# A change to a kernel

A Trainium2 kernel in Tile. Each change is traced through the code before it is run; then its result is given, and at the end why.

## The inputs

From the reference program:

~~~python
D_MODEL = 1024
BATCH = 1
SEQ = 128
DEPTH = 2
DEC_BATCH = 1
DEC_SEQ = 256
PAST_LEN = 128
GRID_W = 64
HEAD_DIM = 64
SCALE = HEAD_DIM ** -0.5
Q_BLOCK = 128
A_HEADS = 8
A_KV_HEADS = 2
A_WINDOW = 128
A_BLOCK = 128
A_Q = A_HEADS * HEAD_DIM
A_KV = A_KV_HEADS * HEAD_DIM
A_COLS = A_Q + 2 * A_KV
B_HEADS = 8
B_W = B_HEADS * HEAD_DIM
B_COLS = 3 * B_W
NA_ROWS = 8
NA_COLS = 16
NA_COL_BLOCK = 16
NA_COL_SPAN = NA_COL_BLOCK + NA_COLS
C_HEADS = 8
C_WIDTH = C_HEADS * HEAD_DIM
DECAY_RANK = 64
ICLR_RANK = 64
GATE_RANK = 128
C_COLS = 3 * C_WIDTH + 2 * DECAY_RANK + 2 * ICLR_RANK + GATE_RANK
SHIFT_WIDTH = 3
GN_EPS = 64e-5
GATE_COLS = 3 * D_MODEL
IN_COLS = A_COLS + B_COLS + C_COLS + GATE_COLS
D_FF = 2816
N_MOD = 9
ROPE_BASE = 10000.0
LN_EPS = 1e-5
NEG_INF = -1e30
ALPHA = (2 * DEPTH) ** 0.25
BETA = (8 * DEPTH) ** -0.25
kernel_name = 'hybrid_dit_window_natten_rwkv7_step'
~~~

The reference program's inputs, by name, type and shape:

~~~text
x_prompt: float32 [1, 128, 1024]
x_sample: float32 [1, 256, 1024]
cache_attn_k: float32 [1, 2, 128, 2, 64]
cache_attn_v: float32 [1, 2, 128, 2, 64]
cache_na_k: float32 [1, 2, 128, 8, 64]
cache_na_v: float32 [1, 2, 128, 8, 64]
state_rwkv: float32 [1, 2, 2, 8, 64, 64]
c: float32 [1, 1024]
c_ctx: float32 [1024]
w_ada: float32 [2, 1024, 9216]
b_ada: float32 [2, 9216]
ffn1_w_in: float32 [2, 1024, 5632]
ffn1_w_out: float32 [2, 2816, 1024]
ffn2_w_in: float32 [2, 1024, 5632]
ffn2_w_out: float32 [2, 2816, 1024]
w_in: float32 [2, 1024, 7296]
w_shift: float32 [2, 3, 1920]
attn_sink: float32 [2, 8]
na_rpb: float32 [2, 8, 15, 31]
decay_w0: float32 [2, 2, 512]
decay_up: float32 [2, 2, 64, 512]
iclr_a0: float32 [2, 2, 512]
iclr_up: float32 [2, 2, 64, 512]
gate_up: float32 [2, 128, 512]
k_k: float32 [2, 512]
k_a: float32 [2, 512]
r_k: float32 [2, 8, 64]
gn_g: float32 [2, 512]
gn_b: float32 [2, 512]
proj_a: float32 [2, 512, 1024]
proj_b: float32 [2, 512, 1024]
proj_c: float32 [2, 512, 1024]
w_out: float32 [2, 1024, 1024]
ln_g: float32 [2, 3, 1024]
ln_b: float32 [2, 3, 1024]
~~~

## The kernel

This version passes the check below. Parts that the changes do not touch are left out, as marked.

~~~python
# ... lines 1 to 4 stand in the diff
from concourse import mybir
F32 = mybir.dt.float32
F32R = mybir.dt.float32r
AF = mybir.ActivationFunctionType
ALU = mybir.AluOpType
AX = mybir.AxisListType
P = 128
D = 1024
NTOK = 384
NCTX = 128
NLAT = 256
KD = D // P
FF = 2816
NF = FF // P
DEPTH = 2
HD = 64
# ... lines 21 to 24 left out
UNIT = 8
CH = 64
NCH = NTOK // CH
NCC, NCL = NCTX // CH, NLAT // CH
NU = 2 * NCH
STREAMS = ((0, NCTX), (NCTX, NTOK))
GRID_W = 64
# ... lines 32 to 37 left out
def _cols(start):
    return np.arange(start, start + P)
def _a_q_cols(m):
    return np.concatenate([np.arange(HD) + A_Q0 + HD * m, np.arange(HD) + A_Q0 + HD * (m + 4)])
C_ORDER = [C_W, C_A, C_G] + [C_K + P * i for i in range(4)] + [C_R + P * i for i in range(4)] + [C_V + P * i for i in range(4)]
CONST_COLS = {}
def _consts():
    groups = ([], [])
    def add(name, a, g=0):
        parts = groups[g]
        a = np.asarray(a, np.float32)
        full = np.zeros((P, a.shape[1]), np.float32)
        full[: a.shape[0]] = a
        CONST_COLS[name] = (sum(p.shape[1] for p in parts), a.shape[1])
        parts.append(full)
    p = np.arange(P)
    add("ident", np.eye(P))
    add("id2", np.concatenate([np.eye(HD), np.eye(HD)], 0))
# ... lines 56 to 72 stand in the diff
        asel[32 * g, 0] = 1.0
        asel[32 * g + 1, 1] = 1.0
    add("asel", asel)
    rot = np.zeros((P, P))
    for e in range(2):
        for i in range(32):
            rot[HD * e + 32 + i, HD * e + i] = -1.0
            rot[HD * e + i, HD * e + 32 + i] = 1.0
    add("rot", rot, 1)
    t = np.arange(NLAT)
    inv = (10000.0 ** (-np.arange(16, dtype=np.float32) / 16)).astype(np.float32)
    ang = np.concatenate([(t // GRID_W).astype(np.float32)[:, None] * inv, (t % GRID_W).astype(np.float32)[:, None] * inv], 1)
    ang = ang.astype(np.float32).T
    add("cos", np.tile(np.cos(ang), (4, 1)), 1)
    add("sin", np.tile(np.sin(ang), (4, 1)), 1)
    s = np.arange(CH)
    incl = (s[:, None] <= s[None, :]).astype(np.float32)
    strict = (s[:, None] < s[None, :]).astype(np.float32)
    add("gmask", np.tile(np.concatenate([incl, strict], 1), (2, 1)))
    c = np.arange(P)
# ... lines 93 to 97 left out
    kc = np.arange(NLAT) % GRID_W
# ... lines 99 to 102 left out
    for b in range(2):
        mb = (lane >= 16 * b) & (lane < 16 * b + NU)
# ... lines 105 to 109 left out
    add("one65", np.tile(np.arange(NCH * (CH + 1)) % (CH + 1) == CH, (P, 1)))
    add("leps", np.full((P, 1), LN_EPS))
    add("geps", np.full((P, 1), GN_EPS))
# ... lines 113 to 117 left out
def _vec_layout():
    off = 0
    for name, n in (
        ("b_ada", 72), ("ln_g", 24), ("ln_b", 24), ("w_shift", 45), ("decay_w0", 8), ("iclr_a0", 8),
        ("k_k", 4), ("k_a", 4), ("r_k", 4), ("gn_g", 4), ("gn_b", 4),
# ... lines 123 to 128 left out
WS_SHAPE = (WS_UNITS, P, UNIT * P)
def _layout(inp):
# ... lines 131 to 133 left out
    out["xt"] = np.ascontiguousarray(x.T.reshape(KD, P, NTOK).transpose(1, 0, 2))
# ... lines 135 to 168 left out
def _weights(inp, order):
# ... lines 170 to 174 left out
    for i, (name, l, k, c) in enumerate(order):
        rows = arows[P * k : P * k + P] if name == "proj_a" else np.arange(P * k, P * k + P)
        cols = _a_q_cols(c[1]) if isinstance(c, tuple) else slice(c, c + P)
# ... lines 178 to 196 left out
def trunk(tc, I, O, order, taps=None, stop=None):
# ... lines 198 to 200 left out
    V, S, G, T = nc.vector, nc.scalar, nc.gpsimd, nc.tensor
# ... lines 202 to 204 left out
    ring = es.enter_context(tc.tile_pool(name="ring", bufs=2))
# ... lines 206 to 208 left out
    G.dma_start(out=con, in_=I["consts"])
    conA = [None]
    def C(name, rows=P):
        o, n = CONST_COLS[name]
        src = conA[0] if name in ("rot", "cos", "sin", "maska", "maskb") else con
        return src[:rows, o : o + n]
    def ps(tag, bufs, name="ps"):
# ... lines 216 to 218 left out
    def atp(name="at"):
        return ps("at", 3, name)
    def rwp(name="rw"):
        return ps("rw", 2, name)
    class Stream:
# ... lines 224 to 233 left out
        def fetch(self):
            raw = ring.tile([P, UNIT * P], F32, tag="raw", bufs=3, name="raw")
            nc.sync.dma_start(out=raw, in_=I["ws"][self.unit])
            self.unit += 1
            hi = ring.tile([P, UNIT * P], F32R, tag="hi", bufs=2, name="hi")
            lo = ring.tile([P, UNIT * P], F32R, tag="lo", bufs=2, name="lo")
# ... lines 240 to 246 left out
        for k, ((wh, wl), (xh, xl)) in enumerate(zip(chunks, xs)):
# ... lines 248 to 250 left out
    def split(dst_h, dst_l, src, lo_eng):
        S.activation(out=dst_h, in_=src, func=AF.Copy)
        lo_eng.tensor_tensor(out=dst_l, in0=src, in1=dst_h.bitcast(F32), op=ALU.subtract)
    cc = cpool.tile([P, KD, 2], F32, name="cc")
    G.dma_start(out=cc, in_=I["cc"])
    cs = cpool.tile([P, KD, 32], F32, name="cs")
    V.memset(cs, 0.0)
    S.activation(out=cs[:, :, 0:2], in_=cc, func=AF.Silu)
# ... lines 259 to 261 left out
        G.dma_start(out=v, in_=I["vec"][l])
        vecs[l] = v
        mods[l] = lpool.tile([P, 72, 2], F32, tag="mods", bufs=2, name=f"mods{l}")
    def vcol(l, name):
        o, n = VEC[name]
        return vecs[l][:, o : o + n]
    def ada(pool, l, g):
# ... lines 269 to 275 left out
        S.activation(out=ev, in_=pa[:, :256], func=AF.Copy)
        pm = rwp("adam")
# ... lines 278 to 280 left out
        V.tensor_tensor(out=mods[l][:, 2 * g : 2 * g + 2, :], in0=pm[:, :4].rearrange("p (a b) -> p a b", b=2), in1=b, op=ALU.add)
# ... lines 282 to 290 left out
    class Norm:
# ... lines 292 to 301 left out
        def add(self, c, po):
            pool = self.pool
            y = ax[c]
            for s, (a, b) in enumerate(STREAMS):
                V.scalar_tensor_tensor(out=y[:, a:b], in0=po[:, a:b], scalar=self.gate[:, c, s : s + 1], in1=y[:, a:b], op0=ALU.mult, op1=ALU.add)
            self.y[c] = y
            if c == 1:
                self.sa = pool.tile([P, NTOK], F32, name="sa")
                G.tensor_tensor(out=self.sa, in0=self.y[0], in1=y, op=ALU.add)
            elif c in (2, 3):
                G.tensor_tensor(out=self.sa, in0=self.sa, in1=y, op=ALU.add)
            if c == 3:
                pm = atp("pilot")
                T.matmul(pm[:, :NTOK], C("ones"), self.sa, start=True, stop=True)
                self.mu = pool.tile([P, NTOK], F32, name="mu")
                S.activation(out=self.mu, in_=pm[:, :NTOK], func=AF.Copy, scale=1.0 / 512)
                for i in range(4):
                    self.center(i, G)
            elif c > 3:
                self.center(c, V)
        def center(self, c, eng):
# ... lines 323 to 325 left out
            sq = pool.tile([P, NTOK], F32, tag="sq", bufs=2, name="sq")
# ... lines 327 to 336 left out
        def finish(self):
# ... lines 338 to 355 left out
                V.tensor_scalar(out=dg[:, 0, b * P : (b + 1) * P], in0=C("ident"), scalar1=rs[:, b : b + 1], scalar2=None, op0=ALU.mult)
                G.tensor_scalar(out=dg[:, 1, b * P : (b + 1) * P], in0=C("ident"), scalar1=nd[:, b : b + 1], scalar2=None, op0=ALU.mult)
            pr, pn = atp("pr"), atp("pn")
# ... lines 359 to 361 left out
            if self.nxt is not None:
# ... lines 363 to 367 left out
                gg = lg[:, j * KD : (j + 1) * KD].unsqueeze(2).to_broadcast([P, KD, 2])
# ... lines 369 to 389 left out
    def ffn(l, name, j, gate_i, nxt, fill):
        with ExitStack() as st:
            pool = st.enter_context(tc.tile_pool(name=f"ffn{l}{j}", bufs=1))
            adap = st.enter_context(tc.tile_pool(name=f"ada{l}{j}", bufs=1))
            xs = []
            for i in range(NF):
                if fill and i >= 2:
                    ada(adap, *fill.pop(0))
                pa, pg = mmp("pa"), mmp("pg")
# ... lines 399 to 416 left out
    def mixer(l, nxt):
# ... lines 418 to 421 left out
        with ExitStack() as st:
            keep = st.enter_context(tc.tile_pool(name=f"keep{l}", bufs=1))
            w = {}
            oa, ob = [], []
            with tc.tile_pool(name=f"att{l}", bufs=1) as pool:
# ... lines 427 to 434 left out
            oc = []
            with tc.tile_pool(name=f"rw{l}", bufs=1) as pool:
# ... lines 437 to 452 left out
        with tc.tile_pool(name=f"mo{l}", bufs=1) as pool:
            xs = []
# ... lines 455 to 466 left out
    def gate(l, i, m, th):
        pz = mmp("pz")
        mm3(pz[:, :NTOK], stream.take("w_in", l, G_0 + D * i + P * m, KD), hs)
        S.activation(out=th, in_=pz[:, :NTOK], func=AF.Tanh, scale=0.5)
        V.tensor_scalar(out=th, in0=th, scalar1=0.5, scalar2=0.5, op0=ALU.mult, op1=ALU.add)
    def gate_tile(keep):
        return keep.tile([P, NTOK], F32, tag="gate", bufs=2, name="gt")
# ... lines 474 to 476 left out
        V.tensor_tensor(out=th, in0=th, in1=pp[:, :NTOK], op=ALU.mult)
# ... lines 478 to 490 left out
    def mixer_fill(l, keep, pool, w, ob, gcd):
# ... lines 492 to 494 left out
        for m in range(KD):
            th = gate_tile(keep)
# ... lines 497 to 502 left out
        for m in range(KD):
            th = gate_tile(keep)
# ... lines 505 to 507 left out
    def softmax_t(pool, views, nk, sinks, pts):
        n = len(views)
        nm = pool.tile([P, n], F32, tag="nm", bufs=3, name="nm")
# ... lines 511 to 516 left out
        V.tensor_scalar(out=nm, in0=nm, scalar1=-1.0, scalar2=None, op0=ALU.mult)
# ... lines 518 to 528 left out
        for i in range(n):
            pt = rwp("pt")
# ... lines 531 to 533 left out
    def token_major(pool, src, tag):
        pt = rwp("vt")
# ... lines 536 to 538 left out
        S.activation(out=vt, in_=pt[:, :NTOK].rearrange("p (b q) -> p b q", q=P), func=AF.Copy)
        return vt
    def half(e):
        return slice(HD * e, HD * e + HD)
# ... lines 543 to 546 left out
        S.activation(out=kh[a], in_=src[a], func=AF.Copy)
        V.tensor_tensor(out=kl[a], in0=src[a], in1=kh[a].bitcast(F32), op=ALU.subtract)
        S.activation(out=kh[b], in_=src[a], func=AF.Copy)
# ... lines 550 to 554 left out
        S.activation(out=q[a], in_=src[a], func=AF.Copy)
        V.tensor_tensor(out=q[b], in0=src[a], in1=q[a].bitcast(F32), op=ALU.subtract)
        return q
    def heads_pair(pool, q_ctx, q_lat, k_ctx, kst, vt, v_cache, bias, sinks, keep, name, backward=False):
        po = atp("po")
        scs = []
        for e in range(2):
            sc = atp("sc")
# ... lines 563 to 568 left out
        for e in range(2):
# ... lines 570 to 580 left out
            for b in range(3):
                vv = vt[:, 1 + b, r] if b < 2 else v_cache[:, r]
                T.matmul(po[r, P:NTOK], vv, ptl[:, :, b, :], start=(b == 0), stop=(b == 2))
        oh = keep.tile([P, NTOK], F32R, tag=f"{name}h", name=f"{name}h")
        ol = keep.tile([P, NTOK], F32R, tag=f"{name}l", name=f"{name}l")
        for a, b in STREAMS:
            src = po[:, a:b]
            if backward and a:
                src = src[:, ::-1]
# ... lines 590 to 595 left out
        V.tensor_tensor(out=t, in0=pr[:, :NLAT], in1=C("sin"), op=ALU.mult)
        G.tensor_tensor(out=dst, in0=src[:, NCTX:], in1=C("cos"), op=ALU.mult)
        V.tensor_tensor(out=dst, in0=dst, in1=t, op=ALU.add)
    def attention_gen(l, pool, keep, oa, ob):
        sink = pool.tile([P, 8], F32, name="sink")
        G.dma_start(out=sink, in_=I["sink"][l].unsqueeze(0).to_broadcast([P, 8]))
        cv = pool.tile([P, P], F32, name="cva")
        G.dma_start(out=cv, in_=I["cva"][l])
        kr = pool.tile([P, NTOK], F32, tag="kr", bufs=1, name="kr")
        G.dma_start(out=kr[:, NLAT:], in_=I["cka"][l])
        pz = mmp("pk")
        mm3(pz[:, :NTOK], stream.take("w_in", l, A_K0, KD), hs)
        kx = pool.tile([P, NTOK], F32, name="kx")
        S.activation(out=kx, in_=pz[:, :NTOK], func=AF.Copy)
        G.dma_start(out=O["o_ka"][l], in_=kx[:, :NCTX])
        pz = mmp("pv")
        mm3(pz[:, :NTOK], stream.take("w_in", l, A_V0, KD), hs)
        vx = pool.tile([P, NTOK], F32, tag="vx", bufs=1, name="vx")
        S.activation(out=vx, in_=pz[:, :NTOK], func=AF.Copy)
        G.dma_start(out=O["o_va"][l], in_=vx[:, :NCTX])
# ... lines 616 to 618 left out
        for m in range(4):
            pz = mmp("pq")
            mm3(pz[:, :NTOK], stream.take("w_in", l, ("aq", m), KD), hs)
            qx = pool.tile([P, NTOK], F32, tag="qx", bufs=2, name="qx")
            S.activation(out=qx, in_=pz[:, :NTOK], func=AF.Copy, scale=0.125)
            qr = pool.tile([P, NLAT], F32, tag="qr", bufs=2, name="qr")
            rope(pool, qx, qr)
            def bias(sl, e, t):
                a = P if t == 0 else 0
                V.tensor_tensor(out=sl[:, a : a + P], in0=sl[:, a : a + P], in1=C("maska")[:, t * P : (t + 1) * P], op=ALU.add)
            oa.append(heads_pair(pool, qx[:, :NCTX], qr, kx[:, :NCTX], kst, vt, cv, bias, sink[:, m : m + 5 : 4], keep, f"o{m}"))
            yield
        cvb = pool.tile([P, 4, P], F32, name="cvb")
        G.dma_start(out=cvb, in_=I["cvb"][l].rearrange("p (a b) -> p a b", b=P))
        for m in range(4):
            bm = pool.tile([P, 2, 2, 4, GRID_W], F32, tag="bm", bufs=1, name="bm")
            for e in range(2):
                for t in range(2):
                    for p in range(2):
                        row = 3 - (2 * t + p)
                        off = ((l * 8 + 2 * m + e) * 15 + 7 - row) * 31 + 15 - (GRID_W - 1)
                        src = bass.AP(tensor=I["rpb"].tensor, offset=off, ap=[[1, GRID_W], [31, 4], [1, GRID_W]])
                        G.dma_start(out=bm[GRID_W * p : GRID_W * (p + 1), t, e], in_=src)
            bv = bm.rearrange("p t e r c -> p (t e) (r c)")
            G.tensor_tensor(out=bv, in0=bv, in1=C("maskb").unsqueeze(1).to_broadcast([P, 4, NLAT]), op=ALU.add)
            kr = pool.tile([P, NTOK], F32, tag="kr", bufs=1, name="krb")
            G.dma_start(out=kr[:, NLAT:], in_=I["ckb"][l][:, m])
            pz = mmp("pkb")
            mm3(pz[:, :NTOK], stream.take("w_in", l, B_K0 + P * m, KD), hs)
            kc = pool.tile([P, NCTX], F32, tag="kc", bufs=2, name="kc")
            S.activation(out=kc, in_=pz[:, :NCTX], func=AF.Copy)
            S.activation(out=kr[:, :NLAT], in_=pz[:, NCTX:NTOK], func=AF.Copy)
            G.dma_start(out=O["o_kb"][l, m], in_=kc)
            kst = [key_stack(pool, kr, e, 2) for e in range(2)]
            pz = mmp("pvb")
            mm3(pz[:, :NTOK], stream.take("w_in", l, B_V0 + P * m, KD), hs)
            vx = pool.tile([P, NTOK], F32, tag="vx", bufs=1, name="vxb")
            S.activation(out=vx, in_=pz[:, :NTOK], func=AF.Copy)
            G.dma_start(out=O["o_vb"][l, m], in_=vx[:, :NCTX])
            vt = token_major(pool, vx, "vt")
            pz = mmp("pqb")
            mm3(pz[:, :NTOK], stream.take("w_in", l, B_Q0 + P * m, KD), hs)
            qx = pool.tile([P, NTOK], F32, tag="qx", bufs=2, name="qxb")
            S.activation(out=qx[:, :NCTX], in_=pz[:, :NCTX], func=AF.Copy, scale=0.125)
            S.activation(out=qx[:, NCTX:], in_=pz[:, NCTX:NTOK][:, ::-1], func=AF.Copy, scale=0.125)
            def bias(sl, e, t, bv=bv):
                V.tensor_tensor(out=sl[:, :NLAT], in0=sl[:, :NLAT], in1=bv[:, 2 * t + e, :], op=ALU.add)
            ob.append(heads_pair(pool, qx[:, :NCTX], qx[:, NCTX:], kc, kst, vt, cvb[:, m], bias, None, keep, f"o{m}", True))
            yield
    C_INDEX = {n: i for i, n in enumerate(["tw", "al", "gl"] + [f"{x}{i}" for x in "krv" for i in range(4)])}
    def conv_gen(l, keep, pool, w, names):
        wsh = vcol(l, "w_shift")
        for nm in names:
# ... lines 672 to 684 stand in the diff
            elif nm == "gl":
                S.activation(out=o, in_=o, func=AF.Tanh, scale=0.5)
                V.tensor_scalar(out=o, in0=o, scalar1=0.5, scalar2=0.5, op0=ALU.mult, op1=ALU.add)
            elif nm == "k3":
                pss = rwp("kss")
# ... lines 690 to 698 stand in the diff
                ka = keep.tile([P, 2, 4], F32, name="ka2")
                V.tensor_scalar(out=ka[:, 0], in0=vcol(l, "k_a"), scalar1=0.5, scalar2=None, op0=ALU.mult)
                V.tensor_scalar(out=ka[:, 1], in0=vcol(l, "k_a"), scalar1=-0.5, scalar2=1.0, op0=ALU.mult, op1=ALU.add)
                w["ka"] = ka
                hb = keep.tile([P, 2, 8], F32, name="hb")
                V.tensor_scalar(out=hb[:, 0], in0=vcol(l, "decay_w0"), scalar1=0.5, scalar2=None, op0=ALU.mult)
# ... lines 705 to 715 stand in the diff
        a, b = chunk_ids(d, j)
        if not both:
            return t[:, b : b + 1]
        if a < b:
            return t[:, a : b + 1 : b - a]
        return t[:, a : (b - 1 if b else None) : b - a]
    def quad(d, h):
# ... lines 723 to 787 stand in the diff
            wq, wi = prods
            lat, ctx = (slice(NCC, NCH), slice(0, NCC)) if d == 0 else (slice(0, NCL), slice(NCL, NCH))
            G.tensor_copy(pcs[:, d, 0, 0:NCC], wq[:, ctx, 0])
            G.tensor_copy(pcs[:, d, 1, :], wq[:, lat, 0])
            kd = pool.tile([P, NTOK], F32, tag="kd", bufs=2, name="kd")
            V.tensor_scalar(out=kd, in0=ta, scalar1=w["ka"][:, 0, p : p + 1], scalar2=w["ka"][:, 1, p : p + 1], op0=ALU.mult, op1=ALU.add)
            G.tensor_tensor(out=kd, in0=kd, in1=rev(k, d), op=ALU.mult)
# ... lines 795 to 800 stand in the diff
            if d:
# ... lines 802 to 828 stand in the diff
        V.tensor_copy(t16[:, 1, 0:1], l16[:, 1, 0:1])
        for i in range(2, 16):
# ... lines 831 to 876 stand in the diff
        for u in range(NU):
            for d in range(2):
                for h in range(2):
                    q = quad(d, h)
                    rmm(pz[q, 16 * u : 16 * u + 16], z1[q, u, :], xt[q, u, 32 * h + 16 : 32 * h + 32], start=True, stop=True)
                q = quad(d, 0)
                rmm(pz[q, 16 * (NU + u) : 16 * (NU + u) + 16], xt[q, u, 0:32], z1[q, u, 0:16], start=True, stop=True)
        pzv = pz[:, : 2 * NU * 16].rearrange("p (x c t) -> p x c t", x=2, t=16)
        for d in range(2):
            q = quad(d, 0)
            V.scalar_tensor_tensor(out=yr[q, 0:NU, 0:16], in0=pzv[q, 1], scalar=C("mh")[q], in1=yr[q, 0:NU, 0:16], op0=ALU.mult, op1=ALU.add)
        for h in range(2):
            o = xt[:, 0:NU, 32 * h + 16 : 32 * h + 32]
# ... lines 890 to 899 stand in the diff
        yield 2.0
        pz = atp("pz4")
        for u in range(NU):
            for d in range(2):
                rmm(pz[quad(d, 0), 32 * u : 32 * u + 32], z2[quad(d, 1), u, :], xt[quad(d, 1), u, 32:], start=True, stop=True)
        for d in range(2):
            q = quad(d, 0)
            S.activation(out=xt[q, 0:NU, 32:], in_=pz[q, : NU * 32].rearrange("p (c t) -> p c t", t=32), func=AF.Copy)
        yield 2.0
        for u0 in (0, 4, 8):
            p3 = atp("p3")
            for u in range(4):
                for d in range(2):
                    rmm(p3[half(d), u * P : (u + 1) * P], xt[half(d), u0 + u, :], atq[half(d), u0 + u, :], start=True, stop=True)
            pv = p3.rearrange("p (c t) -> p c t", t=P)
            V.tensor_copy(atq[:, u0 : u0 + 4, 0:HD], pv[:, :, 0:HD])
# ... lines 916 to 932 stand in the diff
                V.tensor_tensor(out=rp[:, d, c0 : c0 + n, :], in0=mv[:, :, HD:], in1=arc[:, 0, c0 : c0 + n, d, :], op=ALU.add)
            yield 0.5
        for nm, dst in (("pn", nt), ("py", yt)):
            for d in range(2):
                pn = atp(nm)
# ... lines 938 to 955 stand in the diff
            yv = pv[:, 256:512].rearrange("p (d s t) -> p d s t", d=2, s=2)
            jobs = [(d, s, chunk_ids(d, j)[s]) for d in range(2) for s in range(lo, 2)]
            if j < NCL - 1:
                for d, s, c in jobs:
                    for e in range(2):
                        rmm(sv[half(e), d, s], mt[half(e), d, c, :], sp[half(e), d, s], start=True, stop=True)
            for d, s, c in jobs:
                for e in range(2):
                    rmm(yv[half(e), d, s], sp[half(e), d, s], rp[half(e), d, c, :], start=True, stop=True)
            nst = None
            if j < NCL - 1:
                nst = pool.tile([P, 2, 2, HD], F32, tag="state", bufs=2, name="state")
                for d in range(2):
                    V.tensor_tensor(out=nst[:, d, lo:2], in0=sv[:, d, lo:2], in1=idx_slice(nt[:, d], d, j, lo == 0), op=ALU.add)
                    if j == 0:
                        G.tensor_copy(nst[:, d, 0], nt[:, d, chunk_ids(d, 0)[0], :])
            for d in range(2):
                ys = idx_slice(yt[:, d], d, j, lo == 0)
                V.tensor_tensor(out=ys, in0=yv[:, d, lo:2], in1=ys, op=ALU.add)
# ... lines 975 to 1015 stand in the diff
            xt = []
            for c in range(KD):
                t = pool.tile([P, NTOK], F32, name=f"xt{c}")
                G.dma_start(out=t, in_=I["xt"][:, c])
                xt.append(t)
            for g in range(8):
                ada(pool, 0, g)
            for c in range(KD):
                h = pool.tile([P, NTOK], F32, tag="h0", bufs=2, name="h0")
                g1 = pool.tile([P, 2], F32, tag="g10", bufs=2, name="g10")
                V.tensor_scalar(out=g1, in0=mods[0][:, KD + c, :], scalar1=1.0, scalar2=None, op0=ALU.add)
                for s, (a, b) in enumerate(STREAMS):
                    S.activation(out=h[:, a:b], in_=xt[c][:, a:b], func=AF.Identity, scale=g1[:, s : s + 1], bias=mod(0, 0, c, s))
                split(hh[c], hl[c], h, V)
                G.tensor_scalar(out=ax[c], in0=xt[c], scalar1=ALPHA, scalar2=None, op0=ALU.mult)
# ... lines 1031 to 1043 left out
def kernel(**inputs):
    import concourse.bacc as _bacc
    from concourse.bass_utils import run_bass_kernel_spmd as _run
    arrays = _layout(inputs)
    nc = _bacc.Bacc("TRN2", target_bir_lowering=False, num_devices=1)
    I = {n: nc.dram_tensor(n, a.shape, mybir.dt.from_np(a.dtype), kind="ExternalInput").ap() for n, a in arrays.items()}
    I["ws"] = nc.dram_tensor("ws", WS_SHAPE, F32, kind="ExternalInput").ap()
    O = {n: nc.dram_tensor(n, s, F32, kind="ExternalOutput").ap() for n, s in OUT_SHAPES.items()}
    order = []
    with tile.TileContext(nc) as tc:
        trunk(tc, I, O, order)
# ... lines 1055 to 1057 left out
~~~

## The check

Each version is built for the chip and then run in the instruction-level simulator with its race detector on. The run must end, and the outputs must be finite and agree with the reference within bounds. A version can fail by a data race, a semaphore race, a deadlock, NaN or inf, wrong values, a read of memory that it has not written, or a refusal by the build. The simulator fills memory that was never written with NaN and refuses most reads of bytes that still belong to an earlier tile. Tile gives a tile its slot at its first write; tiles of one tag take their slots in the order in which the code first writes them, while other ready work may be reordered; a deadlock over slots is found when the kernel is built. The race detector takes semaphore waits and drains, with what follows from them, as order. Queue order serves between TensorE's matmuls and transposes, except in the row-tile case below; on another engine it does not order a compute instruction's write after an earlier compute instruction's read, whatever the distance. It also counts as data races, when nothing orders them, two engines on one PSUM bank and 32-partition quadrant, reads included; two matmuls from different row tiles of one tiling mode into one bank and quadrant; and two Pool instructions in which different Q7 cores both read or both write the same 16 partitions, the cores being counted from each operand's start partition. A wait on an engine's compute instruction covers its earlier compute instructions. Most reads of SBUF or PSUM bytes last written under another tensor's name are refused, padding included.

## Change 1, to the kernel above

~~~diff
--- before.py
+++ after.py
@@ -1,4 +1,5 @@
 from contextlib import ExitStack
+from itertools import chain
 import numpy as np
 import concourse.bass as bass
 import concourse.tile as tile
@@ -56,17 +57,7 @@
     add("ones", np.ones((P, P)))
     add("cen", np.eye(P) - (p[:, None] // HD == p[None, :] // HD) / HD)
     add("blk", (p[:, None] // HD == p[None, :] // HD).astype(np.float32))
-    sel = np.zeros((P, 4, 8))
-    for j in range(4):
-        for e in range(2):
-            sel[HD * e : HD * e + HD, j, 2 * j + e] = 1.0
-    add("sel8", sel.reshape(P, 32))
-    add("selm", sel.reshape(P, 32) / HD)
-    ex = np.zeros((8, 4, P))
-    for j in range(4):
-        for e in range(2):
-            ex[2 * j + e, j, HD * e : HD * e + HD] = 1.0
-    add("exp8", ex.reshape(8, 512))
+    add("sel", (p[:, None] // HD == np.arange(2)[None, :]))
     add("invd", np.full((P, 1), 1.0 / D))
     asel = np.zeros((P, 2))
     for g in range(4):
@@ -672,13 +663,11 @@
             i = C_INDEX[nm]
             pz = mmp("pc")
             mm3(pz[:, :NTOK], stream.take("w_in", l, C_ORDER[i], KD), hs)
-            z = pool.tile([P, NTOK], F32, tag="z", bufs=2, name="z")
-            S.activation(out=z, in_=pz[:, :NTOK], func=AF.Copy)
             o = keep.tile([P, NTOK], F32, tag=("r" if nm[0] == "r" else nm), bufs=(2 if nm[0] == "r" else 1), name=nm)
             S.activation(out=o, in_=pz[:, :NTOK], func=AF.Copy, scale=wsh[:, 3 * i + 1 : 3 * i + 2])
             for a, b in STREAMS:
-                V.scalar_tensor_tensor(out=o[:, a + 1 : b], in0=z[:, a : b - 1], scalar=wsh[:, 3 * i : 3 * i + 1], in1=o[:, a + 1 : b], op0=ALU.mult, op1=ALU.add)
-                V.scalar_tensor_tensor(out=o[:, a : b - 1], in0=z[:, a + 1 : b], scalar=wsh[:, 3 * i + 2 : 3 * i + 3], in1=o[:, a : b - 1], op0=ALU.mult, op1=ALU.add)
+                V.scalar_tensor_tensor(out=o[:, a + 1 : b], in0=pz[:, a : b - 1], scalar=wsh[:, 3 * i : 3 * i + 1], in1=o[:, a + 1 : b], op0=ALU.mult, op1=ALU.add)
+                V.scalar_tensor_tensor(out=o[:, a : b - 1], in0=pz[:, a + 1 : b], scalar=wsh[:, 3 * i + 2 : 3 * i + 3], in1=o[:, a : b - 1], op0=ALU.mult, op1=ALU.add)
             w[nm] = o
             if nm == "tw":
                 S.activation(out=o, in_=o, func=AF.Tanh)
@@ -690,9 +679,9 @@
                 for p in range(4):
                     sq = pool.tile([P, NTOK], F32, tag="z", bufs=2, name="ksq")
                     S.activation(out=sq, in_=w[f"k{p}"], func=AF.Square, scale=vcol(l, "k_k")[:, p : p + 1])
-                    T.matmul(pss[0:8, :NTOK], C("sel8")[:, 8 * p : 8 * p + 8], sq, start=(p == 0), stop=(p == 3))
-                rn = keep.tile([8, NTOK], F32, name="rn")
-                S.activation(out=rn, in_=pss[0:8, :NTOK], func=AF.Sqrt)
+                    head_sums(pss[:, 6 * p : 6 * p + 6], sq)
+                rn = keep.tile([P, 4, 6], F32, name="rn")
+                S.activation(out=rn, in_=pss[:, 0:24].rearrange("p (a b) -> p a b", b=6), func=AF.Sqrt)
                 V.tensor_scalar(out=rn, in0=rn, scalar1=1e-12, scalar2=None, op0=ALU.max)
                 V.reciprocal(rn, rn)
                 w["rn"] = rn
@@ -705,11 +694,23 @@
                 V.tensor_scalar(out=hb[:, 1], in0=vcol(l, "iclr_a0"), scalar1=0.5, scalar2=None, op0=ALU.mult)
                 w["hb"] = hb
             yield 3.9
+    def head_sums(out, sq):
+        for b in range(3):
+            T.matmul(out[:, 2 * b : 2 * b + 2], sq[:, b * P : (b + 1) * P], C("sel"), start=True, stop=True)
+    def head_spread(pool, rn):
+        rb = pool.tile([P, 3, 2, HD], F32, tag="rb", bufs=1, name="rb")
+        V.tensor_copy(rb, rn.rearrange("p (b e) -> p b e", e=2).unsqueeze(3).to_broadcast([P, 3, 2, HD]))
+        pe = rwp("spread")
+        for b in range(3):
+            rtr(pe[:, b * P : (b + 1) * P], rb[:, b].rearrange("p e f -> p (e f)"))
+        return pe[:, :NTOK]
     def rev(ap, d):
         return ap[:, ::-1] if d else ap
     rw_last = [None]
     def rmm(*a, **k):
         rw_last[0] = T.matmul(*a, **k)
+    def rtr(out, src):
+        rw_last[0] = T.transpose(out, src, C("ident"))
     def chunk_ids(d, j):
         return (j, NCC + j) if d == 0 else (NCL + j, j)
     def idx_slice(t, d, j, both):
@@ -723,65 +724,72 @@
         return slice(HD * d + 32 * h, HD * d + 32 * h + 32)
     def rwkv_gen(l, pool, keep, w, oc):
         gt = pool.tile([P, 2 * NU + 4, 3 * CH], F32, name="gt")
-        V.memset(gt[:, 2 * NU :, 2 * CH :], 0.0)
-        t16 = pool.tile([P, 16, 16], F32, name="t16")
-        V.memset(t16, 0.0)
-        V.memset(t16.rearrange("p a b -> p (a b)")[:, 0:256:17], 1.0)
-        z1 = pool.tile([P, NU, 32], F32, name="z1")
-        V.memset(z1, 0.0)
+        end = gt[:, 2 * NU :].rearrange("p u x -> p (u x)")
+        V.memset(end, 0.0)
+        V.memset(end[:, 0:256:17], 1.0)
+        t16 = end[:, 0:256].rearrange("p (a b) -> p a b", b=16)
+        z1 = end[:, 256 : 256 + 32 * NU].rearrange("p (u t) -> p u t", t=32)
+        fix = (gt, t16, z1)
+        xs = [{} for _ in range(4)]
+        yield from rwkv_prepare(l, 0, w, pool, xs[0])
         for p in range(4):
-            yield from rwkv_pair(l, p, w, pool, gt, t16, z1)
-        yield from rwkv_out(l, w, pool, keep, oc)
-    def rwkv_pair(l, p, w, pool, gt, t16, z1):
-        id2 = C("id2")
+            side = []
+            if p:
+                side.append(rwkv_scan(l, p - 1, w, pool, keep, oc, xs[p - 1]))
+            if p < 3:
+                side.append(rwkv_prepare(l, p + 1, w, pool, xs[p + 1]))
+            side = chain(*side)
+            for cost in rwkv_chunks(l, p, w, pool, fix, xs[p]):
+                yield cost
+                b = next(side, None)
+                if b is not None:
+                    yield b
+            yield from side
+        yield from rwkv_scan(l, 3, w, pool, keep, oc, xs[3])
+    def gd(gt, d):
+        return gt[:, NU * d : NU * d + NU]
+    def ec(t):
+        return t.rearrange("p (e c) n -> p c e n", e=2)
+    def ch(t):
+        return t.rearrange("p (c t) -> p c t", t=CH)
+    def rwkv_prepare(l, p, w, pool, x):
         k, r, v = (w[f"{n}{p}"] for n in ("k", "r", "v"))
         cols = slice(p * P, (p + 1) * P)
-        def gd(d):
-            return gt[:, NU * d : NU * d + NU]
-        def ec(t):
-            return t.rearrange("p (e c) n -> p c e n", e=2)
-        def ch(t):
-            return t.rearrange("p (c t) -> p c t", t=CH)
-        wl = pool.tile([P, 2, P], F32, tag="wl", bufs=2, name="wl")
+        wl = pool.tile([P, 2, P], F32, tag="wl", bufs=1, name="wl")
         G.dma_start(out=wl[:, 0], in_=I["dup_w"][l][:, cols])
         G.dma_start(out=wl[:, 1], in_=I["dup_a"][l][:, cols])
-        st0 = pool.tile([P, 2, HD], F32, tag="st0", bufs=1, name="st0")
+        x["st0"] = st0 = pool.tile([P, 2, HD], F32, tag="st0", bufs=2, name="st0")
         G.dma_start(out=st0, in_=I["st0"][l][:, p])
         nkk = pool.tile([P, NTOK], F32, tag="nkk", bufs=1, name="nkk")
-        V.tensor_scalar(out=nkk, in0=k, scalar1=vcol(l, "k_k")[:, p : p + 1], scalar2=None, op0=ALU.mult)
-        pe = rwp("kex")
-        rmm(pe[:, :NTOK], C("exp8", 8)[:, cols], w["rn"], start=True, stop=True)
-        V.scalar_tensor_tensor(out=nkk, in0=pe[:, :NTOK], scalar=-1.0, in1=nkk, op0=ALU.mult, op1=ALU.mult)
-        pws, pas = [], []
-        for ps_, src, i, mk in ((pws, "tw", 0, atp), (pas, "al", 1, rwp)):
-            for d in range(2):
-                ps_.append(mk("up"))
-                rmm(ps_[d][:, :NTOK], wl[half(d), i, :], w[src][half(d), :], start=True, stop=True)
-        uvs = [pool.tile([P, NU, HD], F32, tag=f"uv{d}", bufs=1, name=f"uv{d}") for d in range(2)]
-        vv = pool.tile([P, NCH, 2, CH], F32, tag="vv", bufs=1, name="vv")
+        V.tensor_scalar(out=nkk, in0=k, scalar1=vcol(l, "k_k")[:, p : p + 1], scalar2=-1.0, op0=ALU.mult, op1=ALU.mult)
+        V.tensor_tensor(out=nkk, in0=nkk, in1=head_spread(pool, w["rn"][:, p]), op=ALU.mult)
+        pws = [rwp("up") for _ in range(2)]
+        for d in range(2):
+            rmm(pws[d][:, :NTOK], wl[half(d), 0, :], w["tw"][half(d), :], start=True, stop=True)
+        ths = []
+        for d in range(2):
+            th = pool.tile([P, NTOK], F32, tag="th", bufs=2, name="th")
+            S.activation(out=th, in_=rev(pws[d][:, :NTOK], d), func=AF.Tanh, scale=0.5, bias=w["hb"][:, 0, 4 * d + p : 4 * d + p + 1])
+            ths.append(th)
+        yield 1.0
+        pas = [rwp("up") for _ in range(2)]
+        for d in range(2):
+            rmm(pas[d][:, :NTOK], wl[half(d), 1, :], w["al"][half(d), :], start=True, stop=True)
+        x["vv"] = vv = pool.tile([P, NCH, 2, CH], F32, tag="vv", bufs=1, name="vv")
         G.tensor_copy(vv[:, :, 0, :], ch(v)[:, ::-1, ::-1])
         S.activation(out=vv[:, :, 1, :], in_=ch(v), func=AF.Copy)
-        yield 1.5
-        for c0, n in ((0, 4), (4, 2)):
-            pv = atp("pv")
-            for c in range(n):
-                rw_last[0] = T.transpose(pv[:, c * P : (c + 1) * P], vv[:, c0 + c].rearrange("p d t -> p (d t)"), C("ident"))
-            pvv = pv[:, : n * P].rearrange("p (c e f) -> p c e f", e=2, f=HD)
-            V.tensor_copy(ec(uvs[0][half(1)])[:, c0 : c0 + n], pvv[half(1)])
-            S.activation(out=ec(uvs[1][half(0)])[:, c0 : c0 + n], in_=pvv[half(0)], func=AF.Copy)
+        x["pcs"] = pcs = pool.tile([P, 2, 2, NCL], F32, tag="pcs", bufs=2, name="pcs")
+        x["arc"] = arc = pool.tile([P, 2, NCH, 2, CH], F32, tag="arc", bufs=2, name="arc")
+        x["bk"] = []
         kds = []
-        pcs = pool.tile([P, 2, 2, NCL], F32, tag="pcs", bufs=2, name="pcs")
-        arc = pool.tile([P, 2, NCH, 2, CH], F32, tag="arc", bufs=1, name="arc")
         for d in range(2):
-            th = pool.tile([P, NTOK], F32, tag="th", bufs=1, name="th")
-            S.activation(out=th, in_=rev(pws[d][:, :NTOK], d), func=AF.Tanh, scale=0.5, bias=w["hb"][:, 0, 4 * d + p : 4 * d + p + 1])
             ta = pool.tile([P, NTOK], F32, tag="ta", bufs=1, name="ta")
             S.activation(out=ta, in_=rev(pas[d][:, :NTOK], d), func=AF.Tanh, scale=0.5, bias=w["hb"][:, 1, 4 * d + p : 4 * d + p + 1])
             prods = []
             for nm, sc, bc in (("wq", -0.5 * DECAY, "dneg"), ("wi", 0.5 * DECAY, "dpos")):
                 t = pool.tile([P, NCH, CH + 1], F32, tag=nm, bufs=1, name=nm)
                 G.memset(t[:, :, CH], 0.0)
-                S.activation(out=t[:, :, :CH], in_=ch(th), func=AF.Exp, scale=sc, bias=C(bc))
+                S.activation(out=t[:, :, :CH], in_=ch(ths[d]), func=AF.Exp, scale=sc, bias=C(bc))
                 f = t.rearrange("p c t -> p (c t)")[:, ::-1]
                 V.tensor_tensor_scan(f, f, C("one65")[:, ::-1], 0.0, ALU.mult, ALU.add)
                 prods.append(t)
@@ -795,6 +803,7 @@
             kds.append(kd)
             V.scalar_tensor_tensor(out=ta, in0=ta, scalar=1.0, in1=rev(nkk, d), op0=ALU.add, op1=ALU.mult)
             bk = pool.tile([P, NCH, 2, CH], F32, tag="bk", bufs=2, name="bk")
+            x["bk"].append(bk)
             V.scalar_tensor_tensor(out=bk[:, :, d, :], in0=ch(ta), scalar=-0.5, in1=wq[:, :, 1:], op0=ALU.mult, op1=ALU.mult)
             G.tensor_tensor(out=bk[:, :, 1 - d, :], in0=ch(kd), in1=wq[:, :, 1:], op=ALU.mult)
             rr, nn = ch(r), ch(nkk)
@@ -802,27 +811,41 @@
                 rr, nn = rr[:, ::-1, ::-1], nn[:, ::-1, ::-1]
             G.tensor_tensor(out=arc[:, 0, :, d, :], in0=rr, in1=wi[:, :, 1:], op=ALU.mult)
             V.tensor_tensor(out=arc[:, 1, :, d, :], in0=nn, in1=wi[:, :, :CH], op=ALU.mult)
-            yield 1.5
+            yield 1.0
+        bo = pool.tile([P, NTOK], F32, tag="kd", bufs=2, name="bo")
+        G.tensor_tensor(out=bo, in0=kds[0], in1=kds[1][:, ::-1], op=ALU.add)
+        S.activation(out=r, in_=r, func=AF.Copy, scale=vcol(l, "r_k")[:, p : p + 1])
+        G.tensor_tensor(out=bo, in0=bo, in1=r, op=ALU.mult)
+        pb = rwp("bon")
+        rmm(pb[:, :NTOK], C("blk"), bo, start=True, stop=True)
+        V.tensor_tensor(out=v, in0=v, in1=pb[:, :NTOK], op=ALU.mult)
+        yield 1.0
+    def rwkv_chunks(l, p, w, pool, fix, x):
+        gt, t16, z1 = fix
+        id2 = C("id2")
+        arc, vv = x["arc"], x["vv"]
+        for d in range(2):
+            bk = x["bk"][d]
             for c0, n in ((0, 4), (4, 2)):
                 pb = atp("pb")
                 for c in range(n):
-                    rw_last[0] = T.transpose(pb[:, c * P : (c + 1) * P], bk[:, c0 + c].rearrange("p d t -> p (d t)"), C("ident"))
-                S.activation(out=ec(gd(d)[:, :, 0:HD])[:, c0 : c0 + n], in_=pb[:, : n * P].rearrange("p (c e f) -> p c e f", e=2, f=HD), func=AF.Copy)
+                    rtr(pb[:, c * P : (c + 1) * P], bk[:, c0 + c].rearrange("p d t -> p (d t)"))
+                S.activation(out=ec(gd(gt, d)[:, :, 0:HD])[:, c0 : c0 + n], in_=pb[:, : n * P].rearrange("p (c e f) -> p c e f", e=2, f=HD), func=AF.Copy)
             for c0, n in ((0, 4), (4, 2)):
-                pg = [atp("pg"), rwp("pg")]
+                pg = [atp("pg"), atp("pg")]
                 for c in range(n):
                     for e in range(2):
                         rmm(pg[e][:, c * P : (c + 1) * P], bk[half(e), c0 + c].rearrange("p d t -> p (d t)"), arc[half(e), :, c0 + c, d, :], start=True, stop=True)
                 for e in range(2):
                     u = NCH * e + c0
-                    V.tensor_tensor(out=gd(d)[:, u : u + n, HD:], in0=pg[e][:, : n * P].rearrange("p (c t) -> p c t", t=P), in1=C("gmask").unsqueeze(1).to_broadcast([P, n, P]), op=ALU.mult)
-            yield 1.5
+                    V.tensor_tensor(out=gd(gt, d)[:, u : u + n, HD:], in0=pg[e][:, : n * P].rearrange("p (c t) -> p c t", t=P), in1=C("gmask").unsqueeze(1).to_broadcast([P, n, P]), op=ALU.mult)
+                yield 0.8
         lu = pool.tile([P, 16, 32], F32, tag="tx", bufs=2, name="lu")
         for d in range(2):
             for h in range(2):
                 src = gt[quad(d, h), NU * d : NU * d + 16, 2 * CH + 32 * h : 2 * CH + 32 * h + 32].rearrange("p u (b i) -> p i b u", i=16)
                 V.transpose(lu[quad(d, h)], src)
-        l16 = pool.tile([P, 16, 16], F32, tag="l16", bufs=1, name="l16")
+        l16 = pool.tile([P, 32 * NU], F32, tag="z2", bufs=1, name="l16")[:, 0:256].rearrange("p (a b) -> p a b", b=16)
         V.tensor_scalar(out=l16, in0=lu[:, :, 0:16], scalar1=C("m0"), scalar2=None, op0=ALU.mult)
         V.scalar_tensor_tensor(out=l16, in0=lu[:, :, 16:32], scalar=C("m1"), in1=l16, op0=ALU.mult, op1=ALU.add)
         pr = pool.tile([P, 225], F32, tag="pr", bufs=1, name="pr")
@@ -831,46 +854,48 @@
             pv = pr[:, : i * i].rearrange("p (c j) -> p c j", j=i)
             V.tensor_tensor(out=pv, in0=l16[:, i, 0:i].unsqueeze(1).to_broadcast([P, i, i]), in1=t16[:, 0:i, 0:i].rearrange("p j c -> p c j"), op=ALU.mult)
             V.tensor_reduce(out=t16[:, i, 0:i], in_=pv, axis=AX.X, op=ALU.add)
+        uvs = [pool.tile([P, NU, HD], F32, tag=f"uv{d}", bufs=1, name=f"uv{d}") for d in range(2)]
+        for c0, n in ((0, 4), (4, 2)):
+            pv = atp("pv")
+            for c in range(n):
+                rtr(pv[:, c * P : (c + 1) * P], vv[:, c0 + c].rearrange("p d t -> p (d t)"))
+            pvv = pv[:, : n * P].rearrange("p (c e f) -> p c e f", e=2, f=HD)
+            for d in range(2):
+                S.activation(out=ec(uvs[d][half(1 - d)])[:, c0 : c0 + n], in_=pvv[half(1 - d)], func=AF.Copy)
+        yield 1.5
         atq = pool.tile([P, NU, P], F32, tag="atq", bufs=1, name="atq")
         for c0, n in ((0, 4), (4, 2)):
             pt = atp("pt")
             for c in range(n):
-                rw_last[0] = T.transpose(pt[:, c * P : (c + 1) * P], arc[:, 1, c0 + c].rearrange("p d t -> p (d t)"), C("ident"))
+                rtr(pt[:, c * P : (c + 1) * P], arc[:, 1, c0 + c].rearrange("p d t -> p (d t)"))
             S.activation(out=ec(atq[:, :, 0:HD])[:, c0 : c0 + n], in_=pt[:, : n * P].rearrange("p (c e f) -> p c e f", e=2, f=HD), func=AF.Copy)
+        yield 1.5
         for u0, n in ((0, 8), (8, 4)):
             pq = atp("pq")
             for u in range(n):
                 for d in range(2):
-                    rmm(pq[half(d), u * HD : (u + 1) * HD], gd(d)[half(1 - d), u0 + u, 2 * CH :], uvs[d][half(1 - d), u0 + u, :], start=True, stop=True)
+                    rmm(pq[half(d), u * HD : (u + 1) * HD], gd(gt, d)[half(1 - d), u0 + u, 2 * CH :], uvs[d][half(1 - d), u0 + u, :], start=True, stop=True)
             S.activation(out=atq[:, u0 : u0 + n, HD:], in_=pq[:, : n * HD].rearrange("p (c t) -> p c t", t=HD), func=AF.Copy)
-        yield 4.0
-        bo = pool.tile([P, NTOK], F32, tag="th", bufs=1, name="bo")
-        G.tensor_tensor(out=bo, in0=kds[0], in1=kds[1][:, ::-1], op=ALU.add)
-        S.activation(out=r, in_=r, func=AF.Copy, scale=vcol(l, "r_k")[:, p : p + 1])
-        G.tensor_tensor(out=bo, in0=bo, in1=r, op=ALU.mult)
-        pb = rwp("bon")
-        rmm(pb[:, :NTOK], C("blk"), bo, start=True, stop=True)
-        V.tensor_tensor(out=v, in0=v, in1=pb[:, :NTOK], op=ALU.mult)
         yield 3.0
         xt = pool.tile([P, 16, CH], F32, tag="xt", bufs=1, name="xt")
         yr = pool.tile([P, 16, 32], F32, tag="yr", bufs=1, name="yr")
         for h in range(2):
-            tx = pool.tile([P, 16, 32], F32, tag="tx", bufs=2, name="tx")
-            for b in range(2):
-                S.activation(out=tx[:, :, 16 * b : 16 * b + 16], in_=t16, func=AF.Copy, scale=C(f"m{b}{h}"))
-            V.transpose(xt[:, :, 32 * h : 32 * h + 32].rearrange("p u (b i) -> p i b u", i=16), tx)
             if h == 0:
                 ty = pool.tile([P, 16, 32], F32, tag="tx", bufs=2, name="ty")
                 for b in range(2):
                     V.tensor_scalar(out=ty[:, :, 16 * b : 16 * b + 16], in0=t16.rearrange("p i c -> p c i"), scalar1=C(f"m{b}"), scalar2=None, op0=ALU.mult)
                 V.transpose(yr.rearrange("p u (b c) -> p c b u", c=16), ty)
+            tx = pool.tile([P, 16, 32], F32, tag="tx", bufs=2, name="tx")
+            for b in range(2):
+                S.activation(out=tx[:, :, 16 * b : 16 * b + 16], in_=t16, func=AF.Copy, scale=C(f"m{b}{h}"))
+            V.transpose(xt[:, :, 32 * h : 32 * h + 32].rearrange("p u (b i) -> p i b u", i=16), tx)
         pz = atp("pz1")
         for u in range(NU):
             for d in range(2):
                 for h in range(2):
                     q = quad(d, h)
                     qh = slice(q.start, q.start + 16)
-                    rmm(pz[q, 16 * u : 16 * u + 16], gd(d)[qh, u, 2 * CH + 32 * h : 2 * CH + 32 * h + 32], yr[qh, u, 0:16], start=True, stop=True)
+                    rmm(pz[q, 16 * u : 16 * u + 16], gd(gt, d)[qh, u, 2 * CH + 32 * h : 2 * CH + 32 * h + 32], yr[qh, u, 0:16], start=True, stop=True)
         S.activation(out=z1[:, :, 0:16], in_=pz[:, : NU * 16].rearrange("p (c t) -> p c t", t=16), func=AF.Copy)
         yield 2.0
         pz = atp("pz2")
@@ -890,10 +915,10 @@
             V.scalar_tensor_tensor(out=o, in0=pzv[:, 0], scalar=C(f"mq{h}"), in1=o, op0=ALU.mult, op1=ALU.add)
         yield 2.0
         pz = atp("pz3")
-        z2 = pool.tile([P, NU, 32], F32, tag="z2", bufs=1, name="z2")
+        z2 = pool.tile([P, 32 * NU], F32, tag="z2", bufs=1, name="z2").rearrange("p (u t) -> p u t", t=32)
         for u in range(NU):
             for d in range(2):
-                rmm(pz[quad(d, 1), 32 * u : 32 * u + 32], gd(d)[quad(d, 0), u, 2 * CH + 32 :], yr[quad(d, 0), u, :], start=True, stop=True)
+                rmm(pz[quad(d, 1), 32 * u : 32 * u + 32], gd(gt, d)[quad(d, 0), u, 2 * CH + 32 :], yr[quad(d, 0), u, :], start=True, stop=True)
         for d in range(2):
             q = quad(d, 1)
             S.activation(out=z2[q], in_=pz[q, : NU * 32].rearrange("p (c t) -> p c t", t=32), func=AF.Copy)
@@ -916,17 +941,17 @@
             for d in range(2):
                 S.activation(out=uvs[d][half(d), u0 : u0 + 4, :], in_=pv[half(d), :, HD:], func=AF.Copy)
             yield 0.5
-        mt = pool.tile([P, 2, NCH, HD], F32, tag="mt", bufs=1, name="mt")
-        nt = pool.tile([P, 2, NCH, HD], F32, tag="nt", bufs=1, name="nt")
-        yt = pool.tile([P, 2, NCH, CH], F32, tag="yt", bufs=1, name="yt")
-        rp = pool.tile([P, 2, NCH, CH], F32, tag="rp", bufs=1, name="rp")
+        x["mt"] = mt = pool.tile([P, 2, NCH, HD], F32, tag="mt", bufs=1, name="mt")
+        x["nt"] = nt = pool.tile([P, 2, NCH, HD], F32, tag="nt", bufs=1, name="nt")
+        x["yt"] = yt = pool.tile([P, 2, NCH, CH], F32, tag="yt", bufs=1, name="yt")
+        x["rp"] = rp = pool.tile([P, 2, NCH, CH], F32, tag="rp", bufs=1, name="rp")
         for c0, n in ((0, 4), (4, 2)):
-            pm = [atp("pm"), rwp("pm")]
+            pm = [atp("pm"), atp("pm")]
             for c in range(n):
                 for e in range(2):
                     for d in range(2):
                         u = NCH * (e ^ d) + c0 + c
-                        rmm(pm[d][half(e ^ d), c * P : (c + 1) * P], atq[half(d), u, 0:HD], gd(d)[half(d), u, 0 : 2 * CH], start=True, stop=True)
+                        rmm(pm[d][half(e ^ d), c * P : (c + 1) * P], atq[half(d), u, 0:HD], gd(gt, d)[half(d), u, 0 : 2 * CH], start=True, stop=True)
             for d in range(2):
                 mv = pm[d][:, : n * P].rearrange("p (c t) -> p c t", t=P)
                 V.tensor_tensor(out=mt[:, d, c0 : c0 + n, :], in0=mv[:, :, 0:HD], in1=id2.unsqueeze(1).to_broadcast([P, n, HD]), op=ALU.add)
@@ -938,18 +963,29 @@
                 for c in range(NCH):
                     for e in range(2):
                         u = NCH * e + c
-                        bt, ut = gd(d)[:, u, 0:HD], uvs[d][:, u, :]
-                        lhs, rhs = (bt, ut) if nm == "pn" else (ut, gd(d)[:, u, CH : 2 * CH])
+                        bt, ut = gd(gt, d)[:, u, 0:HD], uvs[d][:, u, :]
+                        lhs, rhs = (bt, ut) if nm == "pn" else (ut, gd(gt, d)[:, u, CH : 2 * CH])
                         rmm(pn[half(e), c * HD : (c + 1) * HD], lhs, rhs, start=True, stop=True)
                 S.activation(out=dst[:, d], in_=pn[:, : NCH * HD].rearrange("p (c t) -> p c t", t=HD), func=AF.Copy)
             yield 0.5
+    def rwkv_scan(l, p, w, pool, keep, oc, x):
+        mt, nt, yt, rp, pcs = (x[n] for n in ("mt", "nt", "yt", "rp", "pcs"))
+        k, v = w[f"k{p}"], w[f"v{p}"]
+        cols = slice(p * P, (p + 1) * P)
+        gu = pool.tile([P, P], F32, tag="gu", bufs=1, name="gu")
+        G.dma_start(out=gu, in_=I["gup"][l][:, cols])
+        pg = rwp("gg")
+        rmm(pg[:, :NTOK], gu, w["gl"], start=True, stop=True)
+        V.scalar_tensor_tensor(out=v, in0=v, scalar=vcol(l, "gn_b")[:, p : p + 1], in1=pg[:, :NTOK], op0=ALU.add, op1=ALU.mult)
+        gp = pool.tile([P, NTOK], F32, tag="gp", bufs=1, name="gp")
+        S.activation(out=gp, in_=pg[:, :NTOK], func=AF.Copy, scale=vcol(l, "gn_g")[:, p : p + 1])
         state = None
         for j in range(NCL):
             both = j < NCC
             lo = 0 if both and j else 1
             sp = pool.tile([P, 2, 2, HD], F32, tag="sp", bufs=2, name="sp")
             pc = pcs[:, :, lo:2, j].unsqueeze(3).to_broadcast([P, 2, 2 - lo, HD])
-            src = st0.unsqueeze(2) if j == 0 else state[:, :, lo:2]
+            src = x["st0"].unsqueeze(2) if j == 0 else state[:, :, lo:2]
             V.tensor_tensor(out=sp[:, :, lo:2], in0=src, in1=pc, op=ALU.mult)
             pv = rwp("scan")
             sv = pv[:, 0:256].rearrange("p (d s t) -> p d s t", d=2, s=2)
@@ -975,41 +1011,27 @@
             state = nst
             if j == NCC - 1:
                 G.dma_start(out=O["o_st"][l][:, p], in_=state[:, :, 0])
-            yield 1.5
+            yield 1.0
         yf = yt.rearrange("p d c t -> p d (c t)")
         V.tensor_tensor(out=k, in0=yf[:, 0], in1=yf[:, 1, ::-1], op=ALU.add)
         pm = rwp("gm")
         rmm(pm[:, :NTOK], C("cen"), k, start=True, stop=True)
-        S.activation(out=k, in_=pm[:, :NTOK], func=AF.Copy)
+        sq = pool.tile([P, NTOK], F32, tag="th", bufs=2, name="gsq")
+        S.activation(out=sq, in_=pm[:, :NTOK], func=AF.Square)
+        V.tensor_tensor(out=k, in0=pm[:, :NTOK], in1=gp, op=ALU.mult)
         yield 1.0
-    def rwkv_out(l, w, pool, keep, oc):
-        pss = rwp("gss")
-        for i in range(4):
-            sq = pool.tile([P, NTOK], F32, tag="th", bufs=1, name="gsq")
-            S.activation(out=sq, in_=w[f"k{i}"], func=AF.Square)
-            rmm(pss[0:8, :NTOK], C("selm")[:, 8 * i : 8 * i + 8], sq, start=(i == 0), stop=(i == 3))
-        rn = pool.tile([8, NTOK], F32, tag="ta", bufs=1, name="grn")
-        S.activation(out=rn, in_=pss[0:8, :NTOK], func=AF.Sqrt, bias=C("geps", 8))
+        pst = rwp("gss")
+        head_sums(pst, sq)
+        rn = pool.tile([P, 6], F32, tag="grn", bufs=1, name="grn")
+        S.activation(out=rn, in_=pst[:, 0:6], func=AF.Sqrt, bias=C("geps"), scale=1.0 / HD)
         V.reciprocal(rn, rn)
-        yield 8.0
-        for p in range(4):
-            cols = slice(p * P, (p + 1) * P)
-            pe = rwp("gx")
-            rmm(pe[:, :NTOK], C("exp8", 8)[:, cols], rn, start=True, stop=True)
-            gu = pool.tile([P, P], F32, tag="wl", bufs=2, name="gu")
-            G.dma_start(out=gu, in_=I["gup"][l][:, cols])
-            pg = rwp("gg")
-            rmm(pg[:, :NTOK], gu, w["gl"], start=True, stop=True)
-            y = w[f"k{p}"]
-            V.tensor_tensor(out=y, in0=y, in1=pe[:, :NTOK], op=ALU.mult)
-            V.tensor_scalar(out=y, in0=y, scalar1=vcol(l, "gn_g")[:, p : p + 1], scalar2=vcol(l, "gn_b")[:, p : p + 1], op0=ALU.mult, op1=ALU.add)
-            G.tensor_tensor(out=y, in0=y, in1=w[f"v{p}"], op=ALU.add)
-            V.tensor_tensor(out=y, in0=y, in1=pg[:, :NTOK], op=ALU.mult)
-            oh = keep.tile([P, NTOK], F32R, tag=f"o{p}h", name=f"och{p}")
-            ol = keep.tile([P, NTOK], F32R, tag=f"o{p}l", name=f"ocl{p}")
-            split(oh, ol, y, G)
-            oc.append((oh, ol))
-            yield 4.0
+        V.tensor_tensor(out=k, in0=k, in1=head_spread(pool, rn), op=ALU.mult)
+        G.tensor_tensor(out=k, in0=k, in1=v, op=ALU.add)
+        oh = keep.tile([P, NTOK], F32R, tag=f"o{p}h", name=f"och{p}")
+        ol = keep.tile([P, NTOK], F32R, tag=f"o{p}l", name=f"ocl{p}")
+        split(oh, ol, k, G)
+        oc.append((oh, ol))
+        yield 1.0
     with es:
         with tc.tile_pool(name="init", bufs=1) as pool:
             load_vec(0)
~~~

### Trace

1. Hunks in order.
 - `chain` import.
 - Constants: `sel8`, `selm`, `exp8` go; `sel` [128, 2] comes.
 - `conv_gen`: the SBUF copy `z` goes; two VectorE ops now read PSUM `pz`.
 - k3: `head_sums` fills `pss[:, 0:24]`; `rn` becomes [P, 4, 6].
 - New helpers `head_sums`, `head_spread` (tag `rb`, one PSUM `rw` tile) and `rtr`.
 - `rwkv_gen`: `t16` and `z1` become views of the end of `gt`; stages are interleaved with `chain`.
 - `rwkv_prepare`: tags `wl` 1, `st0` 2, `nkk` 1, `th` 2, `vv` 1, `pcs` 2, `arc` 2, `ta` 1, `kd` 2, `bk` 2; `bo` takes tag `kd`.
 - `rwkv_chunks`: `l16` shares tag `z2`; `pg` and `pm` use two `at` tiles; the `tx`/`ty` order changes.
 - `rwkv_scan`: tags `gu`, `gp`, `grn`; `gsq` in `th`; the output is made per pair.

2. `sel`: `p[:, None] // HD == np.arange(2)[None, :]` is [128, 2]; `add` converts the booleans with `np.asarray(a, np.float32)`. `full` is [128, 2] and fully filled. `C("geps")` is [P, 1], filled on all 128 rows by `np.full((P, 1), GN_EPS)`. Whether an omitted line still names `sel8` is not visible.

3. Convolution. For stream (0, 128), `o[:, 1:128] += pz[:, 0:127] * w0`, then `o[:, 0:127] += pz[:, 1:128] * w2`; for (128, 384) the same at 128. Each op has one tensor from PSUM (`pz`) and one from SBUF (`o`). The Trainium skill's PSUM page allows VectorE at most one PSUM tensor input. Do ScalarE's read and VectorE's read of that bank collide? VectorE reads `o`, which the ScalarE activation writes from the same `pz`, so the two are ordered by data. Closed.

4. `head_sums`: for b = 0, `out[:, 0:2]` = `sq[:, 0:128].T @ sel`, a [128 tokens, 2] result; b = 2 fills 4:6. p = 3 fills columns 18:24, so `pss[:, 0:24]` is complete before the Sqrt. Each matmul is its own group with `start=True`, and first_mm clears bits, not data, so repeated starts in one bank lose nothing. In `head_spread`, `rb[token, b, e, f] = rn[token, 2b+e]`, and its transpose gives `pe[64e+f, 128b+token]`. This is the value that `nkk` needs. The sign moved into `scalar2=-1.0`. The scan uses `scale=1.0 / HD` where `selm` had divided. Values agree.

5. `end` is 4 x 192 = 768 words. `t16` takes 0:256, `z1` takes 256:640, the rest stays zero. The diagonal memset 0:256:17 puts ones at the 16 diagonal places. The `lu` transpose with d = 1 reads units 12..27, so units 24..27, columns 128:192, are words 128:192 (`t16`), 320:384 and 512:576 (`z1`), and 704:768 (zero). Do these reach a used value? They land in lanes 12..15 of each 16, and `m0`/`m1` rest on `(lane >= 16 * b) & (lane < 16 * b + NU)`, NU = 12; the lines that turn `mb` into the columns are left out. With that mask those lanes of `l16` are zero times finite, so harmless. All 768 words are written by the memset under the name `gt`.

6. `l16` and `z2` share one slot of tag `z2`. `l16` is last read in the i = 15 step of the recurrence; `z2` is first written after `pz3`, which follows from `yr` built from `t16`. No instruction writes one while reading the other. `ty` before `tx`: tag `tx` has two slots and each tile is consumed by its own transpose. Closed.

7. Interleaving at p = 0: order C1, P1, C2, P2, C3, P3, C4, P4, C5, with C = chunks(0), P = prepare(1). P2 first writes `vv` of pair 1 with `bufs=1`, yet C5 still reads `vv` of pair 0 through `rtr(pv..., vv[:, c0 + c]...)`. Is that a cycle? The C5 transposes need `vv(0)` and an `at` slot; the sides use only `rw` tiles, and no C3..C5 line reads `vv(1)`. The copy can wait while other ready work goes ahead. Similarly `bk(1,1)` in P3 waits for C4's matmuls, which need nothing of P3. From the printed lines no cycle; lines using `rw_last` for ordering are left out. For p >= 1 the six scan segments come first, so P2 follows C8 and the C5 reads are past.

8. Tags within a single `rwkv_prepare`, starting at p = 0, before any interleaving. `th`: d = 0 takes slot 0, d = 1 slot 1, both read in the two exponent passes. `ta`: one slot, d = 1 after d = 0's last use into `bk`. `kd`: in trip d = 0, `kd = pool.tile([P, NTOK], F32, tag="kd", bufs=2, name="kd")` takes slot 0, is written by `V.tensor_scalar(out=kd, ...)` and kept by `kds.append(kd)`. Trip d = 1 takes slot 1 the same way. Both slots are now held.

9. Next: `bo = pool.tile([P, NTOK], F32, tag="kd", bufs=2, name="bo")`, a third tile of the tag. Its first write is `G.tensor_tensor(out=bo, in0=kds[0], in1=kds[1][:, ::-1], op=ALU.add)`. Which slot can it get? Slot 0 is freed only after every access of `kds[0]`, and this add is one of them. Slot 1 is freed only after every access of `kds[1]`, also this add. The add needs a slot to issue, and each release needs the add to have finished. Before the change `bo` used tag `th`, whose last tile was already consumed by the exponents, so no loop existed. Could the tag have a third slot? Both requests say `bufs=2`, and both are in the same `pool`. Could `bo` be first written elsewhere? No: the next line, `in0=bo`, reads it. The cycle holds on every schedule.

10. Remaining places. `gsq` in tag `th`: ScalarE writes it from PSUM `pm`, reads no `th` tile, and earlier `ths` are consumed. `pg = [atp, atp]` and `pm` need two of three `at` slots, each emptied by VectorE. In the scan, `yt`, `mt`, `nt`, `rp` have one slot each: `mt(1)` is first written late in chunks(1), after six scan segments of pair 0 placed after C1..C6. `rwp("gm")`, `gss` and `spread` follow one another, and `gm` is free once `gsq` and `k` have been made. `k`, `oh` and `ol` are whole-tile writes. No second fault is seen there.

11. Weighing: the riskiest orderings in step 7 do not close a loop in the printed lines. Step 9 does, in the very first `rwkv_prepare`, independent of timing: `bo` waits for a `kd` slot that only its own first write can release. Slot allocation happens in the build, so the forecast is a deadlock reported there, before any value is computed.

Verdict before the run: it deadlocks (chance of passing: 3 in 100).

### Result

The version deadlocked.

~~~text
DeadlockException: Deadlock detected!
Tile gu_7487 (needed by I-7488, InstDMACopy from kernel.py::976) is waiting for a slot of tag 'gu' (without tag= or offset=, a tile's tag is its name) of pool 'rw0' (bufs=1); all of that tag's slots are held by gu_6558.
Tile wi_5913 (needed by I-5914, InstMemset from kernel.py::791) is waiting for a slot of tag 'wi' (without tag= or offset=, a tile's tag is its name) of pool 'rw0' (bufs=1); all of that tag's slots are held by wi_5836.
Tile hi_5998 (needed by I-6000, InstActivation from kernel.py::231) is waiting for a slot of tag 'hi' (without tag= or offset=, a tile's tag is its name) of pool 'ring' (bufs=2); all of that tag's slots are held by hi_5735, hi_5877.
Tile wl_6916 (needed by I-6917, InstDMACopy from kernel.py::759) is waiting for a slot of tag 'wl' (without tag= or offset=, a tile's tag is its name) of pool 'rw0' (bufs=1); all of that tag's slots are held by wl_5791.
Tile raw_6335 (needed by I-6336, InstDMACopy from kernel.py::227) is waiting for a slot of tag 'raw' (without tag= or offset=, a tile's tag is its name) of pool 'ring' (bufs=3); all of that tag's slots are held by raw_5996, raw_6029, raw_6247.
Tile bo_5725 (needed by I-5726, InstTensorTensor from kernel.py::816) is waiting for a slot of tag 'kd' of pool 'rw0' (bufs=2); all of that tag's slots are held by kd_5695, kd_5716.
Tile wq_5909 (needed by I-5910, InstMemset from kernel.py::791) is waiting for a slot of tag 'wq' (without tag= or offset=, a tile's tag is its name) of pool 'rw0' (bufs=1); all of that tag's slots are held by wq_5832.
Tile nkk_6921 (needed by I-6922, InstTensorScalarPtr from kernel.py::764) is waiting for a slot of tag 'nkk' (without tag= or offset=, a tile's tag is its name) of pool 'rw0' (bufs=1); all of that tag's slots are held by nkk_5796.
[cut]
~~~

## Trying a fix

Step 9 found it: bo_5725 needs a slot of tag 'kd' (bufs=2) of pool 'rw0', held by kd_5695 and kd_5716, both read by I-5726, its own first write. Tag `th`, which held `bo` before the change, has consumed its tiles by then.

~~~diff
--- before.py
+++ after.py
@@ -813,5 +813,5 @@
             V.tensor_tensor(out=arc[:, 1, :, d, :], in0=nn, in1=wi[:, :, :CH], op=ALU.mult)
             yield 1.0
-        bo = pool.tile([P, NTOK], F32, tag="kd", bufs=2, name="bo")
+        bo = pool.tile([P, NTOK], F32, tag="th", bufs=2, name="bo")
         G.tensor_tensor(out=bo, in0=kds[0], in1=kds[1][:, ::-1], op=ALU.add)
         S.activation(out=r, in_=r, func=AF.Copy, scale=vcol(l, "r_k")[:, p : p + 1])
~~~

`bo` takes the older `th` slot, whose exponents are complete without the add, so both `kds` can stay live. Size and slot counts remain unchanged. The other waits in the cut message are likely downstream. The remaining risk is a hidden cycle: `vv` and the `o0h` tiles wait for readers written later, and left-out pacing and `rw_last` ordering could close one. No printed dependency does, so a pass is likelier. Chance of passing: 77 in 100.

The patched version passed the check.

The run confirms that `bo` in tag `th` breaks the loop and that no cycle shows elsewhere; the patched version was not run on a chip. This cures the fault for the check and keeps the change whole. `bo` turns through the two `th` slots, so a later `th` or `gsq` tile may wait for it. The `o0h` remark rested on left-out lines. No other place needs mending.

## Why change 1 failed

Tile gives a slot at a tile's first write and releases it only after every access of its holder. An instruction that first writes one tile while reading live tiles in all the slots of its tag therefore waits for itself. `kds.append(kd)` hands both tiles on to the add, and its reads keep both slots held. Before the change `bo` used tag `th`, whose last tile the exponents had already consumed; that separation protected these lines.

On a chip. The build stops while the instructions are being ordered, so no program exists and nothing reaches a chip.

The trace in hindsight. Steps 8 and 9 decided it, and what they say of the slots holds. One detail in step 9 is false: "the next line, `in0=bo`, reads it". The next line is `S.activation(out=r, in_=r, ...)`; the `in0=bo` multiply is the second line after the add, and the argument is unaffected.

Step 6 says that each tile of tag `tx` is consumed by its own transpose. That holds for `tx` and `ty`, but `lu`, also of that tag, is written by its transpose and read by the two VectorE ops that make `l16`, which closes no loop.

Step 5 rested in part on left-out mask lines, and step 7 left open the ordering through `rw_last`. The patched version keeps the interleaving, the single `vv` slot, the `end` views and the PSUM reads in the convolution, so its pass settles those doubts for this check. The trace named no second fault, and none showed.

To carry over. When a change moves a temporary to another pool tag, list the live tiles of that tag at its first write; if the tiles in all `bufs` slots each still have an access that is the writing instruction itself, or one that must come after it, the build deadlocks.
